# Layer-0 modulation chunks 2 and 3 moved to the elementwise path and interleaved with the qa, v and u projection weights, with an accumulating DMA for one sum and a different scratch for the v squares

A Trainium2 kernel in Tile, reviewed for correctness before it was run.

## The reference

~~~python
import jax, jax.numpy as jnp
from jax import lax
import numpy as np
D_MODEL = 1024
BATCH = 1
SEQ = 128
DEPTH = 2
DEC_BATCH = 1
DEC_SEQ = 512
PAST_LEN = 128
GRID_W = 64
N_AB = (DEPTH + 1) // 2
N_C = DEPTH // 2
MLA_HEADS = 8
QK_NOPE_DIM = 64
QK_ROPE_DIM = 32
V_HEAD_DIM = 64
Q_LORA_RANK = 384
KV_LORA_RANK = 256
ROPE_BASE = 10000.0
ROPE_AXIS_DIM = QK_ROPE_DIM // 2
Q_BLOCK = 128
ATTN_SCALE = (QK_NOPE_DIM + QK_ROPE_DIM) ** -0.5
GMLP_GROUPS = 8
GMLP_CHUNK = 128
GMLP_WIDTH = D_MODEL // 2
GMLP_GROUP_DIM = GMLP_WIDTH // GMLP_GROUPS
QA_END = Q_LORA_RANK
KVA_END = QA_END + KV_LORA_RANK
KPE_END = KVA_END + QK_ROPE_DIM
IN_AB = KPE_END + 2 * GMLP_WIDTH
MIX_AB = MLA_HEADS * V_HEAD_DIM + GMLP_WIDTH
POOL_WINDOWS = (2, 4, 8, 16)
POOL_GROUP_DIM = D_MODEL // len(POOL_WINDOWS)
D_FF = 4 * D_MODEL
N_MOD = 6
EPS = 1e-6
kernel_name = 'hybrid_mla_gmlp_pool_diffusion_step'
def rms_norm(x, g):
    x32 = x.astype(jnp.float32)
    y = x32 * lax.rsqrt(jnp.mean(x32 * x32, axis=-1, keepdims=True) + EPS)
    return (y * g.astype(jnp.float32)).astype(x.dtype)
def axial_angles(n_tokens):
    rows = n_tokens // GRID_W
    row = jnp.repeat(jnp.arange(rows), GRID_W).astype(jnp.float32)
    col = jnp.tile(jnp.arange(GRID_W), rows).astype(jnp.float32)
    inv = ROPE_BASE ** (-jnp.arange(0, ROPE_AXIS_DIM, 2, dtype=jnp.float32) / ROPE_AXIS_DIM)
    return jnp.stack([row[:, None] * inv, col[:, None] * inv], axis=1)
def apply_axial_rope(x, ang):
    B, T, H, _ = x.shape
    F = QK_ROPE_DIM // 4
    xr = x.reshape(B, T, H, 2, 2, F)
    x1, x2 = xr[..., 0, :], xr[..., 1, :]
    cos = jnp.cos(ang)[:, None].astype(x.dtype)
    sin = jnp.sin(ang)[:, None].astype(x.dtype)
    out = jnp.stack([x1 * cos - x2 * sin, x2 * cos + x1 * sin], axis=-2)
    return out.reshape(x.shape)
def mla_attention(q_nope, q_pe, k_nope, k_pe, v):
    B, T, H, _ = q_nope.shape
    nb = T // Q_BLOCK
    qn = q_nope.reshape(B, nb, Q_BLOCK, H, QK_NOPE_DIM).swapaxes(0, 1)
    qp = q_pe.reshape(B, nb, Q_BLOCK, H, QK_ROPE_DIM).swapaxes(0, 1)
    def block(args):
        qn_b, qp_b = args
        s = (jnp.einsum('bqhd,bkhd->bhqk', qn_b, k_nope)
             + jnp.einsum('bqhd,bkd->bhqk', qp_b, k_pe))
        p = jax.nn.softmax(s.astype(jnp.float32) * ATTN_SCALE, axis=-1).astype(v.dtype)
        return jnp.einsum('bhqk,bkhd->bqhd', p, v)
    o = lax.map(block, (qn, qp))
    return o.swapaxes(0, 1).reshape(B, T, H * V_HEAD_DIM)
def chunk_gmlp(u, v, v_g, w_s, b_s):
    B, T, _ = v.shape
    vn = rms_norm(v, v_g).reshape(B, T // GMLP_CHUNK, GMLP_CHUNK, GMLP_GROUPS, GMLP_GROUP_DIM)
    s = jnp.einsum('gpq,bnqgc->bnpgc', w_s, vn) + b_s.T[:, :, None]
    return u * s.reshape(B, T, GMLP_WIDTH)
def mixer_ab(h, w_in, q_a_g, kv_a_g, w_q_b, w_kv_b, v_g, w_s, b_s, w_out, ang, ctx_ckv, ctx_kpe):
    B, T, _ = h.shape
    z = h @ w_in
    q_a, kv_a, k_pe = z[..., :QA_END], z[..., QA_END:KVA_END], z[..., KVA_END:KPE_END]
    uv = jax.nn.gelu(z[..., KPE_END:])
    q = (rms_norm(q_a, q_a_g) @ w_q_b).reshape(B, T, MLA_HEADS, QK_NOPE_DIM + QK_ROPE_DIM)
    q_nope, q_pe = q[..., :QK_NOPE_DIM], q[..., QK_NOPE_DIM:]
    c_kv = rms_norm(kv_a, kv_a_g)
    if ang is None:
        keys_ckv, keys_kpe = c_kv, k_pe
    else:
        q_pe = apply_axial_rope(q_pe, ang)
        k_pe_rot = apply_axial_rope(k_pe[:, :, None, :], ang)[:, :, 0, :]
        keys_ckv = jnp.concatenate([ctx_ckv, c_kv], axis=1)
        keys_kpe = jnp.concatenate([ctx_kpe, k_pe_rot], axis=1)
    L = keys_ckv.shape[1]
    kv = (keys_ckv @ w_kv_b).reshape(B, L, MLA_HEADS, QK_NOPE_DIM + V_HEAD_DIM)
    k_nope, v = kv[..., :QK_NOPE_DIM], kv[..., QK_NOPE_DIM:]
    attn = mla_attention(q_nope, q_pe, k_nope, keys_kpe, v)
    gm = chunk_gmlp(uv[..., :GMLP_WIDTH], uv[..., GMLP_WIDTH:], v_g, w_s, b_s)
    out = jnp.concatenate([attn, gm], axis=-1) @ w_out
    return out, c_kv, k_pe
def pool_mixer(h, w_pool, scale):
    B, T, _ = h.shape
    h32 = h.astype(jnp.float32)
    cs = jnp.concatenate([jnp.zeros_like(h32[:, :1]), jnp.cumsum(h32, axis=1)], axis=1)
    t = jnp.arange(T)
    outs = []
    for gi, w in enumerate(POOL_WINDOWS):
        sl = slice(gi * POOL_GROUP_DIM, (gi + 1) * POOL_GROUP_DIM)
        start = jnp.clip(t - w // 2, 0, T)
        end = jnp.clip(t + w // 2, 0, T)
        cnt = (end - start).astype(jnp.float32)[None, :, None]
        mean = (cs[:, end, sl] - cs[:, start, sl]) / cnt
        outs.append((mean - h32[..., sl]).astype(h.dtype) @ w_pool[gi])
    return jnp.concatenate(outs, axis=-1) * scale
def squared_relu_mlp(h, w1, w2):
    a = jax.nn.relu(h @ w1)
    return (a * a) @ w2
def trunk(x, cond, ang, ctx_ckv, ctx_kpe, w_mod, b_mod, norm1_g, norm2_g, w_in_ab, q_a_g, kv_a_g,
          w_q_b, w_kv_b, gmlp_v_g, w_spatial, b_spatial, w_out_ab, w_pool, pool_scale,
          w_ff1, w_ff2, final_g):
    ckv_list, kpe_list = [], []
    for l in range(DEPTH):
        mod = (jax.nn.silu(cond) @ w_mod[l] + b_mod[l]).reshape(-1, 1, N_MOD * D_MODEL)
        sh1, sc1, g1, sh2, sc2, g2 = jnp.split(mod, N_MOD, axis=-1)
        h = rms_norm(x, norm1_g[l]) * (1 + sc1) + sh1
        if l % 2 == 0:
            i = l // 2
            c_ckv = None if ang is None else ctx_ckv[:, i]
            c_kpe = None if ang is None else ctx_kpe[:, i]
            mix, ckv, kpe = mixer_ab(h, w_in_ab[i], q_a_g[i], kv_a_g[i], w_q_b[i], w_kv_b[i],
                                     gmlp_v_g[i], w_spatial[i], b_spatial[i], w_out_ab[i],
                                     ang, c_ckv, c_kpe)
            if ang is None:
                ckv_list.append(ckv)
                kpe_list.append(kpe)
        else:
            mix = pool_mixer(h, w_pool[l // 2], pool_scale[l // 2])
        x = x + g1 * mix
        h = rms_norm(x, norm2_g[l]) * (1 + sc2) + sh2
        x = x + g2 * squared_relu_mlp(h, w_ff1[l], w_ff2[l])
    return rms_norm(x, final_g), ckv_list, kpe_list
def setup_inputs(seed: int = 0) -> dict:
    key = jax.random.key(seed)
    ks = jax.random.split(key, 26)
    f32 = jnp.float32
    def nrm(k, shape, scale):
        return jax.random.normal(k, shape, f32) * scale
    def gain(k, shape):
        return 1.0 + 0.02 * jax.random.normal(k, shape, f32)
    D = D_MODEL
    return {
        'x_prompt': nrm(ks[0], (BATCH, SEQ, D), 1.0),
        'x_sample': nrm(ks[1], (DEC_BATCH, DEC_SEQ, D), 1.0),
        'cache_ckv': nrm(ks[2], (DEC_BATCH, N_AB, PAST_LEN, KV_LORA_RANK), 1.0),
        'cache_kpe': nrm(ks[3], (DEC_BATCH, N_AB, PAST_LEN, QK_ROPE_DIM), 1.0),
        'c': nrm(ks[4], (DEC_BATCH, D), 1.0),
        'c_ctx': nrm(ks[5], (D,), 1.0),
        'w_mod': nrm(ks[6], (DEPTH, D, N_MOD * D), 0.5 * D ** -0.5),
        'b_mod': nrm(ks[7], (DEPTH, N_MOD * D), 0.02),
        'norm1_g': gain(ks[8], (DEPTH, D)),
        'norm2_g': gain(ks[9], (DEPTH, D)),
        'w_in_ab': nrm(ks[10], (N_AB, D, IN_AB), D ** -0.5),
        'q_a_g': gain(ks[11], (N_AB, Q_LORA_RANK)),
        'kv_a_g': gain(ks[12], (N_AB, KV_LORA_RANK)),
        'w_q_b': nrm(ks[13], (N_AB, Q_LORA_RANK, MLA_HEADS * (QK_NOPE_DIM + QK_ROPE_DIM)), Q_LORA_RANK ** -0.5),
        'w_kv_b': nrm(ks[14], (N_AB, KV_LORA_RANK, MLA_HEADS * (QK_NOPE_DIM + V_HEAD_DIM)), KV_LORA_RANK ** -0.5),
        'gmlp_v_g': gain(ks[15], (N_AB, GMLP_WIDTH)),
        'w_spatial': nrm(ks[16], (N_AB, GMLP_GROUPS, GMLP_CHUNK, GMLP_CHUNK), GMLP_CHUNK ** -0.5),
        'b_spatial': gain(ks[17], (N_AB, GMLP_GROUPS, GMLP_CHUNK)),
        'w_out_ab': nrm(ks[18], (N_AB, MIX_AB, D), MIX_AB ** -0.5),
        'w_pool': nrm(ks[19], (N_C, len(POOL_WINDOWS), POOL_GROUP_DIM, POOL_GROUP_DIM), POOL_GROUP_DIM ** -0.5),
        'pool_scale': gain(ks[20], (N_C, D)),
        'w_ff1': nrm(ks[21], (DEPTH, D, D_FF), D ** -0.5),
        'w_ff2': nrm(ks[22], (DEPTH, D_FF, D), D_FF ** -0.5),
        'final_g': gain(ks[23], (D,)),
    }
def reference(x_prompt, x_sample, cache_ckv, cache_kpe, c, c_ctx, w_mod, b_mod, norm1_g, norm2_g,
              w_in_ab, q_a_g, kv_a_g, w_q_b, w_kv_b, gmlp_v_g, w_spatial, b_spatial, w_out_ab,
              w_pool, pool_scale, w_ff1, w_ff2, final_g):
    y_prompt, ckv_list, kpe_list = trunk(
        x_prompt, c_ctx, None, None, None, w_mod, b_mod, norm1_g, norm2_g, w_in_ab, q_a_g, kv_a_g,
        w_q_b, w_kv_b, gmlp_v_g, w_spatial, b_spatial, w_out_ab, w_pool, pool_scale,
        w_ff1, w_ff2, final_g)
    new_ckv = jnp.stack(ckv_list, axis=1)
    new_kpe = jnp.stack(kpe_list, axis=1)
    ang = axial_angles(x_sample.shape[1])
    y_sample, _, _ = trunk(
        x_sample, c, ang, cache_ckv, cache_kpe, w_mod, b_mod, norm1_g, norm2_g, w_in_ab, q_a_g, kv_a_g,
        w_q_b, w_kv_b, gmlp_v_g, w_spatial, b_spatial, w_out_ab, w_pool, pool_scale,
        w_ff1, w_ff2, final_g)
    return (y_prompt, y_sample, new_ckv, new_kpe)
_first_inputs = setup_inputs
def setup_inputs(seed=0):
    import zlib
    import numpy as np
    out = dict(_first_inputs(seed))
    spreads = {}
    factors = {'cache_ckv': 8.0,
     'cache_kpe': 8.0,
     'norm1_g': 3.017,
     'norm2_g': 21.001,
     'q_a_g': 27.112,
     'kv_a_g': 26.987,
     'gmlp_v_g': 94.52,
     'b_spatial': 98.148,
     'pool_scale': 151.017,
     'final_g': 24.822}
    for name, (base, spread) in spreads.items():
        noise = np.random.default_rng([zlib.crc32(name.encode()), seed]).standard_normal(out[name].shape)
        drawn = base * np.exp(spread * noise) if base else spread * noise
        out[name] = __import__('jax').numpy.asarray(drawn.astype(out[name].dtype))
    for name, factor in factors.items():
        out[name] = (out[name] * factor).astype(out[name].dtype)
    return out
_narrow_inputs = setup_inputs
def setup_inputs(seed=0):
    out = dict(_narrow_inputs(seed))
    wider = {'gmlp_v_g': 3.53, 'b_spatial': 3.49, 'pool_scale': 6.18, 'final_g': 3.27}
    for name, times in wider.items():
        mean = out[name].mean()
        out[name] = (mean + times * (out[name] - mean)).astype(out[name].dtype)
    return out
_drawn_inputs = setup_inputs
def setup_inputs(seed=0):
    import zlib
    import numpy as np
    out = dict(_drawn_inputs(seed))
    spreads = {}
    factors = {}
    for name, (base, spread) in spreads.items():
        noise = np.random.default_rng([zlib.crc32(name.encode()), seed]).standard_normal(out[name].shape)
        drawn = base * np.exp(spread * noise) if base else spread * noise
        out[name] = __import__('jax').numpy.asarray(drawn.astype(out[name].dtype))
    for name, factor in factors.items():
        out[name] = (out[name] * factor).astype(out[name].dtype)
    return out
~~~

## The kernel before

This version passed the check below.

Parts that the change does not touch are left out, as marked.

~~~python
from contextlib import ExitStack
import numpy as np
import concourse.bass as bass
import concourse.tile as tile
from concourse import mybir
from concourse._compat import with_exitstack
from concourse.masks import make_identity
F32 = mybir.dt.float32
F32R = mybir.dt.float32r
AF = mybir.ActivationFunctionType
ALU = mybir.AluOpType
AX = mybir.AxisListType
PSUM = bass.MemoryType.PSUM
DRAM = bass.MemoryType.DRAM
D = 1024
KD = D // 128
NS, NP = 512, 128
T = NS + NP
NT = T // 128
NH = 8
NOPE, ROPE, VD = 64, 32, 64
RQ, RKV = 384, 256
GW = 512
FF = 4096
FB = 4
NFB = FF // (128 * FB)
PAST = 128
NKEY = PAST + T
EPS = 1e-6
EARLY = 2
EARLY_AT = 0
WO_J = 3
WO_N = 6
WO_B = 3
WO_P = (1, 3, 5, 7)
WO_D = ((0, 6), (6, 2)), ((0, 2), (2, 2), (4, 2), (6, 2))
SCALE = float((NOPE + ROPE) ** -0.5)
PAD = 8
HW = 344
RAWB = 5
POOL_AT = 6
FSTEP = (2, 0, 2, 1, 1, 1, 1, 1)
ZPOOL = 2
FIRST = True
YOUT = (
# ... lines 46 to 48 left out
FPOOL = (0,)
MID = {6: (2, 1, 0, 3)}
WIDE = (1, 2), (4, 4)
NLAST = 1
LAST_N = 6
LAST_K = (4, 5)
STEPS = (4,) * 8
TURNS = '11w', 'w', '10', 'w01', '0w1', '01110', '11W11', '1', 'w0101', 'w1', '', '1', '', '11111', '111', '', '0w'
VM_LAG = 3, 4
AHEAD = (4, 4), (1, 1, 1, 1, 1, 1, 2)
SPLIT = 3
SLOW = "ws", "wkv"
VM_AT = 11, 64
KV_LAG = 1
KV_AT = {0: 0, 2: 1, 4: 3, 6: 5, 7: 7}
UK = 192
QSTEP = 1, 1, 1, 1, 1, 1, 1, 1
ZSTEP = {'v': (2, 2, 2, 2, 2, 2, 2, 2), 'u': (2, 2, 2, 2, 2, 2, 2, 2)}
UCP = 1
MODS = (), (), ()
VLATE = 2
VPOOL = 3, 4
U_ROWS = tuple((k, 2) for k in range(0, KD, 2))
NKV = RKV + ROPE + UK
IN = RQ + RKV + ROPE + 2 * GW
def segs(c):
    out = []
    if c[0] < NS:
        out.append((c[0], min(c[1], NS), 0))
    if c[1] > NS:
        out.append((max(c[0], NS), c[1], 1))
    return out
def run_gen(g):
# ... lines 82 to 88 left out
class Background:
    def __init__(self):
        self.q = []
    def add(self, g):
        self.q.append(g)
    def step(self, n=1):
        while n > 0 and self.q:
            try:
                if next(self.q[0]) == "stop":
                    return
                n -= 1
# ... lines 100 to 104 left out
class Slots:
    def __init__(self, pools):
        self.free = [p for p, n in pools for _ in range(n)]
    def take(self, shape, dtype):
        p = self.free.pop(0)
        return p, p.tile(shape, dtype, tag="w", name="w")
class Weights:
    def __init__(self, nc, raw):
        self.nc, self.raw = nc, raw
        self.items, self.loaded, self.done = [], 0, 0
        self.raw_live, self.raw_cap, self.tiles, self.of = 0, RAWB, {}, {}
        self.raws = {}
        self.slots = None
        self.caps = {}
        self.lo = nc.vector
        self.own = {}
        self.hold = None
        self.slow = ()
        self.later, self.skip = [], False
        self.keep, self.second = {}, None
        self.lag, self.lagging = [], False
    def add(self, key, loads, size, use=None):
        self.items.append((key, loads, size, use))
    def full(self, key):
        return not self.slots.free and not (key[0] == "w1s" and self.second)
# ... lines 130 to 140 left out
    def loads(self):
        while self.loaded < len(self.items):
            key, loads, size, use = self.items[self.loaded]
            self.raw_cap = self.caps.get(key, self.raw_cap)
            if self.raw_live + len(loads) > self.raw_cap:
                return
            ts = []
            for src, shape in loads:
                t = self.raw.tile([128, 1024], F32, tag="raw", name="raw")
# ... lines 150 to 153 left out
                self.nc.sync.dma_start(out=v, in_=src)
                ts.append(t)
            self.raw_live += len(loads)
            self.raws[self.loaded] = ts
            self.loaded += 1
    def pump(self, n=1):
        if self.skip:
            self.skip = False
            return
        while n > 0 and self.done < len(self.items):
            self.lows()
            key, loads, size, use = self.items[self.done]
            own = self.own.get(key)
            if (use is None or key[0] == "w1s") and own is None and self.full(key) or key == self.hold:
                return
            self.loads()
# ... lines 170 to 172 left out
            if use is None:
# ... lines 174 to 179 left out
                self.nc.scalar.activation(out=hi, in_=r, func=AF.Copy)
                eng = self.nc.gpsimd if key[0] in self.slow else self.lo
                if eng is None:
                    self.nc.scalar.activation(out=lo, in_=hi.bitcast(F32), func=AF.Copy, scale=-1.0)
                    src, shape = loads[0]
                    if len(shape) == 2:
                        lo = lo.rearrange("p (k n) -> p k n", k=shape[0])
                    self.nc.gpsimd.dma_start(out=lo, in_=src, accum_op=ALU.add)
                else:
                    self.lag.append(
                        lambda: eng.tensor_tensor(out=lo, in0=r, in1=hi.bitcast(F32), op=ALU.subtract)
                    )
# ... lines 192 to 205 left out
            n_raw = self.keep.pop(key, len(loads))
            self.lag.append(lambda: self.used(n_raw))
            if not self.lagging:
                self.lows()
# ... lines 210 to 222 left out
    def need(self, key):
        while key not in self.tiles:
            self.skip = False
            d = self.done
            self.pump(1)
            assert self.done > d, (key, self.items[self.done][0])
            self.lows()
        if self.lag and key == self.items[self.done - 1][0]:
            self.lows()
        return self.tiles[key]
    def free(self, key):
        del self.tiles[key]
        if key in self.of:
            p = self.of.pop(key)
            if isinstance(p, tuple):
                p, users, o = p
                users[0] -= 1
                if users[0] or o == 0:
                    return
            self.slots.free.append(p)
@with_exitstack
def body(ctx, tc, a):
# ... lines 245 to 250 left out
    def pool(name, bufs, side=None, space=None):
# ... lines 252 to 257 left out
        p = s.enter_context(tc.tile_pool(name=name, bufs=bufs, **kw))
# ... lines 259 to 261 left out
    xp, s_xp = pool("xp", 2)
    rawp, s_raw = pool("rawp", RAWB)
    sc, s_sc = pool("sc", 5)
    dr, s_dr = pool("dr", 1, space=DRAM)
    psa, s_psa = pool("psa", 1, space=PSUM)
# ... lines 267 to 271 left out
    NV = a["vecs"].shape[1]
    vecs = const.tile([128, NV], F32, name="vecs")
    cvec = const.tile([128, KD, 2], F32, name="cvec")
    nc.scalar.dma_start(out=cvec, in_=a["cvec"])
    nc.scalar.dma_start(out=vecs, in_=a["vecs"])
    ident = const.tile([128, 128], F32, name="ident")
    make_identity(nc, ident)
    ones = const.tile([128, 1], F32, name="ones")
    nc.gpsimd.memset(ones, 1.0)
    eps = const.tile([128, 1], F32, name="eps")
    nc.gpsimd.memset(eps, EPS)
    V = {}
    o = 0
# ... lines 285 to 291 left out
    sl = const.tile([128, KD, 2], F32, name="sl")
# ... lines 293 to 295 left out
    cs = const.tile([128, KD, 32], F32, name="cs")
    nc.gpsimd.memset(cs, 0.0)
    vec.tensor_tensor(out=cs[:, :, 0:2], in0=cvec, in1=sl, op=ALU.mult)
    modc = {}
    mod_ps = {}
    def mod_use(l, g, k):
        def use(ts):
            if k == 0:
                mod_ps[l, g] = psa.tile([128, 512], F32, tag="mod", name="mod_ps")
# ... lines 305 to 314 left out
            if k == KD - 1:
                row = sc.tile([128, 512], F32, tag="modrow", name="modrow", bufs=1)
                vec.tensor_copy(row, mod_ps.pop((l, g)))
                mods_due.append(lambda: mod_end(l, g, row))
        return use
    mods_due = []
    def mod_end(l, g, row):
        pt = psa.tile([128, 4, 4, 32], F32, tag="mod", name="mod_pt")
# ... lines 323 to 326 left out
        m = const.tile([128, 4, 4, 2], F32, name=f"mod{l}{g}")
# ... lines 328 to 335 left out
    def mod_done(l, j, m):
        modc[l, j] = m
        if j == 1 or j == 4:
            gain = V["n1" if j == 1 else "n2", l]
            s = const.tile([128, 8, 2], F32, name=f"s{l}{j}")
# ... lines 341 to 345 left out
        if l == 1 and j == 2:
            gp = const.tile([128, 8, 2], F32, name="gp")
# ... lines 348 to 352 left out
    sel = const.tile([128, 2], F32, name="sel")
    b1 = const.tile([128, KD], F32, name="b1")
    mod0_ps = psa.tile([128, 512], F32, tag="mod", name="mod0_ps")
    mod0_row = sc.tile([128, 512], F32, tag="modrow", name="mod0_row", bufs=1)
    dummy = const.tile([128, 1], F32, name="dummy")
    sh0 = const.tile([128, KD, 2], F32, name="sh0")
    s0 = const.tile([128, KD, 2], F32, name="s0")
# ... lines 360 to 376 left out
    def mod0_cols(f, p):
# ... lines 378 to 386 left out
        )
    def add_mod(l, g, ks=range(KD)):
        for k in ks:
            w = a["w_mod"][l, k * 128:(k + 1) * 128, :]
            st.add(
                ("mod", l, g, k),
                [(w[:, g * 2048 + h * 1024:g * 2048 + (h + 1) * 1024], (1024,)) for h in range(2)],
                0,
                mod_use(l, g, k),
            )
    one = cs.rearrange("p k n -> p (k n)")[:, 31:63]
    nc.gpsimd.memset(one[:, 0:1], 1.0)
    def vmod_use(l, j, k):
        def use(ts):
            if k == 0:
                mod_ps[l, j] = [rawp.tile([128, 1024], F32, tag="raw", name=f"acc{c}") for c in range(2)]
            acc, raw = mod_ps[l, j], ts[0]
            w = [cs[:, k, c:c + 1] for c in range(2)]
            if k == 0:
                vec.tensor_scalar(out=acc[0], in0=raw, scalar1=w[0], scalar2=None, op0=ALU.mult)
            else:
                vec.scalar_tensor_tensor(out=acc[0], in0=raw, scalar=w[0], in1=acc[0], op0=ALU.mult, op1=ALU.add)
            if k == KD - 1:
                st.later += [[VM_LAG[0], lambda: vmod_sum(l, j)], [VM_LAG[1], lambda: vmod_end(l, j)]]
            def rest():
                act(out=raw if k else acc[1], in_=raw, func=AF.Copy, scale=w[1])
                if k:
                    nc.gpsimd.tensor_tensor(out=acc[1], in0=acc[1], in1=raw, op=ALU.add)
            return rest
        return use
    def vmod_sum(l, j):
        acc = mod_ps.pop((l, j))
        ps = psa.tile([128, 512], F32, tag="mod", name="mod_ps")
        for q in range(4):
            mm(
                ps[32 * q:32 * q + 32, :], lhsT=one, rhs=acc[q % 2][:, 512 * (q // 2):512 * (q // 2) + 512],
                start=True, stop=True, tile_position=(0, 32 * q),
            )
        row = sc.tile([128, 512], F32, tag="modrow", name="modrow", bufs=1)
        vec.tensor_copy(row, ps)
        mod_ps[l, j] = row
    def vmod_end(l, j):
        row = mod_ps.pop((l, j))
        pt = psa.tile([128, 4, 4, 32], F32, tag="mod", name="vmod_pt")
        for i in range(4):
            nc.tensor.transpose(pt[:, i, :, :].rearrange("p q n -> p (q n)"), row[:, tok(i)], ident)
        m = const.tile([128, 8, 2], F32, name=f"mod{l}{j}")
        for h in range(2):
            b = V["b_mod", l][:, 8 * j + 4 * h:8 * j + 4 * h + 4]
            vec.tensor_tensor(
                out=m[:, 4 * h:4 * h + 4, :], in0=pt[:, :, 2 * h:2 * h + 2, 0],
                in1=b.unsqueeze(2).to_broadcast([128, 4, 2]), op=ALU.add,
            )
        mod_done(l, j, m)
    def vmods(l):
        for j in range(6):
            for k in range(KD):
                w = a["w_mod"][l, k * 128:(k + 1) * 128, j * 1024:(j + 1) * 1024]
                yield ("mod", l, j, k), [(w, (1024,))], 0, vmod_use(l, j, k)
            yield None
    def tok(t):
        return slice(t * 128, (t + 1) * 128)
    def rows(w, k0, nk, c0, n):
        return w[k0 * 128:(k0 + nk) * 128, c0:c0 + n].rearrange("(k p) n -> p k n", p=128)
    w_in = a["w_in"]
    kv_k = {0: 1, 1: 2, 3: 2, 5: 2, 7: 1}
    for f in range(KD):
        st.add(("mod0", f), [(a["w_m0"][f, h], (1024,)) for h in range(2)], 0, lambda ts, f=f: mod0_rows(ts, f))
        if f in KV_AT:
            k0 = KV_AT[f]
            nk = kv_k[k0]
            st.add(("kv", k0), [(rows(w_in, k0, nk, RQ, NKV), (nk, NKV))], nk * NKV)
    for k in range(0, KD, 2):
        st.add(("qa", k), [(rows(w_in, k, 2, 0, RQ), (2, RQ))], 2 * RQ)
    for k in range(0, KD, 2):
        st.add(("v", k), [(rows(w_in, k, 2, IN - GW, GW), (2, GW))], 1024)
    for k, n in U_ROWS:
        st.add(("u", k), [(rows(w_in, k, n, RQ + NKV, GW - UK), (n, GW - UK))], n * (GW - UK))
    for k in range(3):
        st.add(("wq", k), [(a["w_qx"][k * 128:(k + 1) * 128, :], (1024,))], 1024)
    st.add(("ws",), [(a["w_sp"], (1024,))], 1024)
    for k in range(2):
        st.add(("wkv", k), [(a["w_kvx"][k * 128:(k + 1) * 128, :], (1024,))], 1024)
    add_mod(0, 1)
    add_mod(0, 2)
    st.hold = ("mod", 0, 1, 0)
    wo_k = (0, 4, 1, 5, 2, 6, 7, 3)
    for k in wo_k:
        st.add(("wo", k), [(a["w_out"][k * 128:(k + 1) * 128, :], (1024,))], 1024)
    W1 = set()
    def add_w1(l, b):
        k = 0
        while k < KD:
            n = 1 if (l, b) == (0, 0) and k < 4 else 2
            W1.add(("w1", l, b, k))
            st.add(("w1", l, b, k), [(rows(a["w_ff1"][l], k, n, b * 512, 512), (n, 512))], n * 512)
            k += n
    def w1s_use(l, b, p, i):
        def use(ts):
# ... lines 486 to 492 left out
            todo = {0: (g0, f0, g0, ALU.subtract), 1: (g0, g1, g0, ALU.subtract), 2: (f0, g0, f0, ALU.add),
                    4: (g0, f1, g0, ALU.subtract)}.get(i)
            def lows():
                vec.tensor_tensor(out=w[:, 1], in0=src, in1=w[:, 0].bitcast(F32), op=ALU.subtract)
                if todo:
                    vec.tensor_tensor(out=todo[0], in0=todo[1], in1=todo[2], op=todo[3])
            st.lag.append(lows)
        return use
    fast = {}
# ... lines 502 to 516 left out
    add_w1(0, 0)
    vm = vmods(1)
    for b in range(1, NFB + 1):
        n0 = len(st.items)
        if b < NFB:
            add_w1(0, b)
        add_w2(0, b - 1)
        ws, st.items[n0:] = st.items[n0:], []
        for i, w in enumerate(ws):
            st.items.append(w)
            v = next(vm, None) if VM_AT[0] <= 8 * b + i < VM_AT[1] else None
            if v:
                st.items.append(v)
                st.caps.setdefault(v[0], RAWB - 2)
    add_w1(1, 0)
    add_w1(1, 1)
# ... lines 533 to 536 left out
    def new_x():
        hs = [xp.tile([128, 4, T], F32, tag="X", name=f"x{i}") for i in range(2)]
# ... lines 539 to 544 left out
    ssx = const.tile([128, NT], F32, name="ssx")
    wkv_t = [right0.tile([128, 2, 1024], F32R, name=f"wkv{k}") for k in range(2)]
    tq = right.tile([128, 2, T], F32, name="tq")
    junk = tq.rearrange("p a t -> p (a t)")[:, 0:1024]
    xr = right.tile([128, KD, T], F32, tag="vn", name="xr")
    xts = xr.rearrange("p k t -> p (k t)").rearrange("p (t n) -> p t n", t=NT)
    for t in range(NT):
        xt = xts[:, t, :]
        nc.sync.dma_start(out=xt, in_=a["x"][tok(t), :])
        act(out=junk, in_=xt, func=AF.Square, accum_out=ssx[:, t:t + 1])
        for q in range(2):
            pt = psp.tile([128, 4, 128], F32, tag="z", name="xt_ps")
# ... lines 557 to 560 left out
    def rsqrt_cols(ss, n, dim, nm, scale=1.0):
        y, t, v = (sc.tile([128, 8], F32, tag="m", name=nm + i, bufs=10)[:, 0:n] for i in "ytv")
# ... lines 563 to 571 left out
    def subtiles(c):
        n = c[1] - c[0]
        out = [(o, 0) for o in range(0, n - 127, 128)]
        if n % 128:
            out.append((n - 128, 128 - n % 128))
        return out
    def spread(R, y, c):
# ... lines 579 to 583 left out
    class Norm:
        n_made = 0
        def __init__(self, x, c, eng=None, first=0):
            self.x, self.c, self.n = x, c, c[1] - c[0]
            self.eng = eng or nc.gpsimd
            self.wait, self.pairs = [], None
            self.first = first
# ... lines 591 to 593 left out
            self.psum = lambda: psa.tile([128, 512], F32, tag="a", name="R_ps")
        def new(self, nm):
            return sc.tile([128, 328], F32, tag="n", name=nm)[:, 0:self.n]
        def square(self, k):
            if self.pairs is None:
                q = self.new("sq")
            else:
                if self.seen % 2 == 0:
                    self.pairs.append(new_hc("sq").bitcast(F32))
                q = self.pairs[-1][:, self.seen % 2, 0:self.n]
            act(out=q, in_=self.x[k][:, self.c[0]:self.c[1]], func=AF.Square)
            self.add()
            self.seen += 1
            if self.seen == 1:
                self.acc = q
            elif self.seen <= KD - NLAST:
                self.wait.append(q)
                if self.eng is nc.gpsimd or self.seen <= self.first:
                    self.add()
            else:
                self.last.append(q)
        def add(self):
            eng = nc.gpsimd if self.seen <= self.first else self.eng
            for q in self.wait:
                eng.tensor_tensor(out=self.acc, in0=self.acc, in1=q, op=ALU.add)
            self.wait = []
        def rest(self):
# ... lines 621 to 625 left out
            for j, (o, _) in enumerate(sub):
                for i, q in enumerate([self.acc] + self.last):
                    mm(cols[:, j:j + 1], lhsT=q[:, o:o + 128], rhs=ones, start=(i == 0), stop=(i == len(self.last)))
            y = rsqrt_cols(cols, len(sub), D, self.nm)
# ... lines 630 to 633 left out
    def new_hc(nm):
        return hp.tile([128, 2, HW], F32R, tag="h", name=nm)
    def new_h(nm):
        return hp.tile([128, T], F32R, tag="h", name=nm)
    def norm_h(N, s, sh, H):
# ... lines 639 to 641 left out
        for k in range(KD + 1):
            if k < KD:
                t = N.new("ht")
                ts.append(t)
                H.append(new_hc(f"h{k}"))
                for c0, c1, m in segs(c):
                    v = slice(c0 - c[0], c1 - c[0])
# ... lines 649 to 672 left out
    Rx = psa.tile([128, 512], F32, tag="a", name="Rx_ps")
    spread(Rx, rx, (0, NS))
    misc = psp.tile([128, 512], F32, tag="z", name="misc_ps")
    spread(misc[:, 0:NP], rx[:, 4:], (NS, T))
    H = [(new_h(f"hh{k}"), new_h(f"hl{k}")) for k in range(KD)]
# ... lines 678 to 699 left out
    def z_block(nm, items, n, pre=None):
        ps = [psp.tile([128, 512], F32, tag="z", name=f"{nm}_ps") for _ in range(NT)]
        for k0, nk in items:
# ... lines 703 to 710 left out
                        (H[k][0][:, tok(t)], H[k][1][:, tok(t)]),
                        (w[:, 0, o:o + n], w[:, 1, o:o + n]),
                        k == 0,
                        k == KD - 1,
                    )
                    if t == 2:
                        bg.step(ZSTEP[nm][k])
            st.free((nm, k0))
            if k0 != items[-1][0]:
                st.pump(2)
        return ps
    gkv = right.tile([128, RKV], F32, name="gkv")
    kcs = right.tile([128, 2, NS // 128, ROPE], F32, name="kcs")
    kpe = right.tile([128, 6, ROPE], F32, name="kpe")
    ps_kv = [psp.tile([128, 512], F32, tag="z", name="kv_ps") for _ in range(NT)]
    def kv_step(k):
        k0 = max(j for j in kv_k if j <= k)
        w = st.need(("kv", k0))
        n = NKV
# ... lines 730 to 757 left out
    kvt = right.tile([128, 6 * (RKV + 128) + NT * UK], F32, tag="vn", name="kvt")
# ... lines 759 to 761 left out
    xs = dr.tile([128, KD, T], F32, name="xs")
# ... lines 763 to 765 left out
    gv = right.tile([128, GW], F32, name="gv")
# ... lines 767 to 775 left out
    sskv = const.tile([128, NT], F32, name="sskv")
    def kv_post():
        nc.sync.dma_start(out=a["new_kpe"], in_=kpe[:, NT, :])
        rot = sc.tile([128, 328], F32, tag="n", name="rot")[:, 0:256].rearrange("p (a t f) -> p a t f", a=2, t=4)
# ... lines 780 to 786 left out
        for i in range(4):
            nc.gpsimd.tensor_copy(kvt[:, :, RKV + i * ROPE:RKV + (i + 1) * ROPE], kpe)
        for t in range(NT):
            junk = sc.tile([128, 328], F32, tag="n", name="junk")
            act(out=junk[:, 0:RKV], in_=kvt[:, 1 + t, 0:RKV], func=AF.Square, accum_out=sskv[:, t:t + 1])
        yield
        rkv = rsqrt_cols(sskv, NT, RKV, "rkv")
        yield
        for t in range(NT):
            v = kvt[:, 1 + t, 0:RKV]
            vec.scalar_tensor_tensor(out=v, in0=v, scalar=rkv[:, t:t + 1], in1=gkv, op0=ALU.mult, op1=ALU.mult)
        nc.gpsimd.dma_start(out=a["new_ckv"], in_=kvt[:, NT, 0:RKV])
        yield
        yield
        yield
    ckvT = [right0.tile([128, 3, NKEY], F32R, name=f"ckvT{i}") for i in range(2)]
    def ckv_post():
        for j in range(6):
            p = psa.tile([128, 3, 128], F32, tag=("a", "mod")[j % 2], name="ckvT_ps")
# ... lines 806 to 813 left out
    qaT = [right.tile([128, 3, T], F32R, name=f"qaT{i}") for i in range(2)]
    ps_qa = {(m, c): psp.tile([128, 512], F32, tag="z", name="qa_ps") for m in range(3) for c in C0}
    for k0 in range(0, KD, 2):
        w = st.need(("qa", k0))
        for k in (k0, k0 + 1):
            o = (k - k0) * RQ
            for m in range(3):
# ... lines 821 to 823 left out
                        (w[:, 0, o + m * 128:o + (m + 1) * 128], w[:, 1, o + m * 128:o + (m + 1) * 128]),
                        (H[k][0][:, c[0]:c[1]], H[k][1][:, c[0]:c[1]]),
                        k == 0,
                        k == KD - 1,
                    )
                if m != 1:
                    bg.step()
        st.free(("qa", k0))
        if k0 < KD - 2:
            st.pump(2)
    bg.drain()
    ug = [xp.tile([128, NT, GW], F32, tag="X", name=f"ug{i}") for i in range(2)]
    ssq = ug[0].rearrange("p t n -> p (t n)")[:, 0:T]
    qs = ug[1].rearrange("p t n -> p (t n)")[:, 0:3 * T].rearrange("p (m n) -> p m n", m=3)
    for m in range(3):
        for c in C0:
            dst, p = qs[:, m, c[0]:c[1]], ps_qa[m, c][:, 0:c[1] - c[0]]
            if c is C0[0]:
                act(out=dst, in_=p, func=AF.Copy)
            else:
                vec.tensor_copy(dst, p)
    def qa_post():
        for m in range(3):
            g = V["q_a_g"][:, m:m + 1]
            act(out=qaT[0][:, m, :], in_=qs[:, m, :], func=AF.Copy, scale=g)
            if m:
                act(out=xsq, in_=qs[:, m, :], func=AF.Square)
                nc.gpsimd.tensor_tensor(out=ssq, in0=ssq, in1=xsq, op=ALU.add)
            else:
                act(out=ssq, in_=qs[:, m, :], func=AF.Square)
            vec.scalar_tensor_tensor(
                out=qaT[1][:, m, :], in0=qs[:, m, :], scalar=g, in1=qaT[0][:, m, :].bitcast(F32),
# ... lines 856 to 859 left out
        p = psa.tile([128, 512], F32, tag="a", name="ssq_ps")
# ... lines 861 to 864 left out
        for c, j0 in (((0, NS), 0), ((NS, T), 4)):
            R = psa.tile([128, 512], F32, tag="a", name="Rq_ps")[:, 0:c[1] - c[0]]
# ... lines 867 to 870 left out
            yield "stop"
    xsq = ug[0].rearrange("p t n -> p (t n)")[:, T:2 * T]
    bg.add(qa_post())
    ps_v = z_block("v", [(k, 2) for k in range(0, KD, 2)], GW)
    bg.drain()
    ssv = const.tile([128, NT], F32, name="ssv")
    for t in range(NT):
        act(out=ug[1][:, t, :], in_=ps_v[t], func=AF.Gelu_apprx_tanh)
    act(out=ug[0][:, :, 0:UK], in_=u0, func=AF.Gelu_apprx_tanh)
    vn = right.tile([128, 2, NT, GW], F32R, tag="vn", name="vn")
    def v_post():
        for t in range(NT):
            junk = sc.tile([128, 512], F32, tag="modrow", name="junk5", bufs=1)
            act(out=junk, in_=ug[1][:, t, :], func=AF.Square, accum_out=ssv[:, t:t + 1])
            yield
        rv_ = rsqrt_cols(ssv, NT, GW, "rv")
        yield
        for t in range(NT):
            if t == VLATE:
                act(out=dummy, in_=eps, func=AF.Gelu_apprx_tanh)
                yield "late"
            v = ug[1][:, t, :]
            vec.scalar_tensor_tensor(out=v, in0=v, scalar=rv_[:, t:t + 1], in1=gv, op0=ALU.mult, op1=ALU.mult)
            hi, lo = vn[:, 0, t, :], vn[:, 1, t, :]
            act(out=hi, in_=v, func=AF.Copy)
            (nc.gpsimd if t in VPOOL else vec).tensor_tensor(out=lo, in0=v, in1=hi.bitcast(F32), op=ALU.subtract)
            yield
    vp = v_post()
    bg.add(until(vp, "late"))
    ps_u = z_block("u", U_ROWS, GW - UK)
    for t in range(NT):
        if t < UCP:
            vec.tensor_copy(ug[0][:, t, UK:GW], ps_u[t][:, 0:GW - UK])
        else:
            act(out=ug[0][:, t, UK:GW], in_=ps_u[t][:, 0:GW - UK], func=AF.Gelu_apprx_tanh)
    if UCP:
        act(out=ug[0][:, 0:UCP, UK:GW], in_=ug[0][:, 0:UCP, UK:GW], func=AF.Gelu_apprx_tanh)
    bg.drain()
    bg.add(vp)
# ... lines 910 to 914 left out
    for h in range(NH):
        q = (new_h(f"qh{h}"), new_h(f"ql{h}"))
        Q.append(q)
        for c in C0:
            n = c[1] - c[0]
            p = psp.tile([128, 512], F32, tag="z", name="q_ps")[:, 0:n]
# ... lines 921 to 929 left out
            t = sc.tile([128, 328], F32, tag="n", name="qt")[:, 0:n]
# ... lines 931 to 940 left out
    wkv = [st.need(("wkv", k)) for k in range(2)]
    st.hold = "wo", wo_k[0]
    ws = st.need(("ws",))
    for g in range(8):
        p = psp.tile([128, NT, 64], F32, tag="z", name="gm_ps")
        mm3(
            p,
            (ws[:, 0, tok(g)], ws[:, 1, tok(g)]),
            (vn[:, 0, :, g * 64:(g + 1) * 64], vn[:, 1, :, g * 64:(g + 1) * 64]),
            True,
            True,
        )
        u = ug[0][:, :, g * 64:(g + 1) * 64]
        vec.scalar_tensor_tensor(out=u, in0=p, scalar=V["b_s"][:, g:g + 1], in1=u, op0=ALU.add, op1=ALU.mult)
        if g in MODS[0]:
# ... lines 956 to 960 left out
    kT = [kvp.tile([128, NH, NKEY], F32R, name=f"kT{i}") for i in range(2)]
    vv = kvp.tile([128, 6, NH, VD], F32, name="vv")
    for i in range(2):
        ev = kT[i].rearrange("p (a b) n -> p a b n", b=2)
        nc.gpsimd.dma_start(
            out=ev[64:128, :, 0, :], in_=ckvT[i][64:128, 2, :].unsqueeze(1).to_broadcast([64, NH // 2, NKEY])
        )
        nc.gpsimd.dma_start(
            out=ev[0:64, :, 1, :], in_=ckvT[i][0:64, 2, :].unsqueeze(1).to_broadcast([64, NH // 2, NKEY])
        )
    for hp_ in range(NH // 2):
        for c0 in (0, 384):
            p = psp.tile([128, 512], F32, tag="z", name="kT_ps")[:, 0:384]
# ... lines 974 to 982 left out
            for e in range(2):
                r = slice(64 * e, 64 * e + 64)
                hi, lo = (t[r, 2 * hp_ + e, c0:c0 + 384] for t in kT)
                act(out=hi, in_=p[r, :], func=AF.Copy)
                now.append((lo, p[r, :], hi))
            late(*now)
            if hp_ * 2 + c0 // 384 in MODS[1]:
                st.pump()
    for j in range(6):
        p = psp.tile([128, 512], F32, tag="z", name="v_ps")
# ... lines 993 to 1014 left out
    PT = [at.tile([128, 4, 5, 128], F32, name="PT0"), xp.tile([128, 4, 5, 128], F32, tag="X", name="PT1")]
    PTp = rawp.tile([128, 2, 128], F32, tag="raw", name="PTp")
    O, G = {}, {}
# ... lines 1018 to 1021 left out
    def scores(i):
# ... lines 1023 to 1025 left out
        ps = ps_s.tile([128, 2, 512], F32, tag="s", name="s_ps")
# ... lines 1027 to 1045 left out
    def maxima(i):
# ... lines 1047 to 1050 left out
        m = sc.tile([128, 8], F32, tag="m", name="m", bufs=10)
# ... lines 1052 to 1058 left out
    def exps(i):
# ... lines 1060 to 1063 left out
        P = at.tile([128, 5 * 128], F32, tag="P", name="P", bufs=4)
        if kind == "s":
            act(
                out=P.rearrange("p (a b) -> p a b", a=2), in_=v, func=AF.Exp, bias=m[:, 0:1],
                accum_out=m[:, 2:3],
            )
        else:
            for e in range(2):
                act(
                    out=P[:, e * 128:(e + 1) * 128], in_=v[:, e, :], func=AF.Exp, bias=m[:, e:e + 1],
                    accum_out=m[:, 2 + e:3 + e],
                )
        cell[i] = (P, m)
    def scale(i):
# ... lines 1078 to 1084 left out
        for e in range(n):
            Pe = P[:, e * w:(e + 1) * w]
            nc.gpsimd.tensor_scalar(
                out=Pe, in0=Pe, scalar1=m[:, 4 + e:5 + e], scalar2=1.0, op0=ALU.mult, op1=ALU.mult
            )
# ... lines 1090 to 1094 left out
    def t_bank():
        if st.items[st.done][0][0] == "mod":
            return ps_t.tile([128, 512], F32, tag="t", name="t_ps")
        n_t[0] += 1
        if n_t[0] % 3:
            return ps_t.tile([128, 512], F32, tag="t", name="t_ps")
        return psa.tile([128, 512], F32, tag="mod", name="t_ps")
    def transposes(i):
        kind, h, t = steps[i]
        todo = []
        if kind == "s":
            P = cell.pop(i)[0]
            part = PT[h % 2].rearrange("p t j n -> p (t j n)")
            for j in range(5):
# ... lines 1109 to 1112 left out
                if b % 4 == 3:
                    v = slice((b - 3) * 128, (b + 1) * 128)
                    todo.append((part[:, v], cell["pt"]))
            return todo
        pt = t_bank()
        if kind == "p":
            P = cell.pop(i)[0]
            for e in range(2):
                nc.tensor.transpose(pt[:, tok(e)], P[:, tok(e)], ident)
            todo.append((PTp, pt[:, 0:256].rearrange("p (j n) -> p j n", j=2)))
        else:
            G[h] = [new_hc(f"g{h}{ci}") for ci in range(2)]
            p2 = t_bank()
            for j in range(NT):
                dst = pt[:, tok(j)] if j < 3 else p2[:, tok(j - 3)]
                nc.tensor.transpose(dst, ug[0][:, j, h * 128:(h + 1) * 128], ident)
            late = []
            for src, c0, c1 in ((pt, 0, 384), (p2, 384, T)):
                for ci, c in enumerate(C0):
                    a0, a1 = max(c0, c[0]), min(c1, c[1])
                    if a0 < a1:
                        hi, lo = (G[h][ci][:, i_, a0 - c[0]:a1 - c[0]] for i_ in range(2))
                        late.append((hi, lo, src[:, a0 - c0:a1 - c0]))
            cell["late"] = late
        return todo
# ... lines 1138 to 1145 left out
    def heads_out(p_, ps, t0, n):
        o = out_tiles(p_)
        los = []
        for ci, c in enumerate(C0):
            a0, a1 = max(t0, c[0]), min(t0 + n, c[1])
            if a0 < a1:
                src = ps[:, a0 - t0:a1 - t0]
                hi, lo = (o[ci][:, j, a0 - c[0]:a1 - c[0]] for j in range(2))
                act(out=hi, in_=src, func=AF.Copy)
                los.append((hi, lo, src))
        return lows_of(los)
    def values(i, now):
        kind, h, t = steps[i]
        if kind == "s" and h % 2 and t == 3:
            ps = psa.tile([128, 512], F32, tag="a", name="o_ps")
# ... lines 1161 to 1168 left out
        elif kind == "g":
            ps = psa.tile([128, 512], F32, tag="mod" if h == NH // 2 - 1 else "a", name="op_ps")
# ... lines 1171 to 1178 left out
    WO_AT = n_st + EARLY_AT
# ... lines 1180 to 1221 left out
    for k in range(4):
        st.own["w1", 0, 0, k] = lambda: fa.tile([128, 2, 512], F32R, tag="aa", name="w1h")
# ... lines 1224 to 1237 left out
    def bank(nm, n):
        return psm.tile([128, 512], F32, tag="m", name=nm)[:, 0:n]
    OG = [O[k] if k < 4 else G[k - 4] for k in range(8)]
    H = [[], []]
    for ci, c in enumerate(C0):
        n = c[1] - c[0]
        N = Norm(x, c)
# ... lines 1245 to 1269 left out
    def mlp(l, C, H, lead, CL, per_d, per_c, mid, tick=None, turn=None, seven=False):
        A = {}
# ... lines 1272 to 1288 left out
        def square_relu(b, f, pss):
            if (b, f) not in A:
                A[b, f] = fa.tile([128, 2, T], F32R, tag="aa", name="aa")
            aa = A[b, f]
            r = fr.tile([128, 2, 344], F32, tag="r", name="r").rearrange("p a n -> p (a n)")
# ... lines 1294 to 1320 left out
        B = {}
        def sums(k, where):
            n = C[0][1]
            q, s = (fr.tile([128, 2, HW], F32, tag="r", name=f"ts{i}")[:, :, 0:n] for i in range(2))
# ... lines 1325 to 1361 left out
        def up7(b, p):
# ... lines 1363 to 1380 left out
            for j in (f, g):
                A[b, j] = fa.tile([128, 2, T], F32R, tag="aa", name="aa")
                rs[j] = fr.tile([128, 2, HW], F32, tag="r", name="r").rearrange("p a n -> p (a n)")
            def new(nm):
                return sc.tile([128, 328], F32, tag="n", name=nm)[:, 0:n]
# ... lines 1386 to 1467 left out
        def room(k):
# ... lines 1469 to 1473 left out
            if k == 2:
                cell["room"] = [fa.tile([128, 2, T], F32R, tag="aa", name="room") for _ in range(3)]
# ... lines 1476 to 1573 left out
    cnt = const.tile([128, 4, 4, 8], F32, name="cnt")
    nc.gpsimd.dma_start(out=cnt, in_=a["cnt"])
    norms = {}
    G_ORDER, POOL_ORDER = (3, 2, 1, 0), (2, 1, 0, 3)
    HALO = 16
# ... lines 1579 to 1586 left out
    def pool_h(ci):
        N = norms[C0[ci]]
# ... lines 1589 to 1602 left out
    def keep():
        n = C0[0][1]
        row = sc.tile([128, 512], F32, tag="modrow", name="halo", bufs=1)
# ... lines 1606 to 1608 left out
    def next_h():
        for g in G_ORDER:
            hg[1, g] = fa.tile([128, 2, 344], F32, tag="aa", name=f"hh{g}")
# ... lines 1612 to 1614 left out
    def windows(ci, g, eng):
        c = C1[ci]
        W = 2 << g
        j0 = pcol(ci, c[0]) - W // 2
        L = pcol(ci, c[1] - 1) + W // 2 - j0
# ... lines 1620 to 1624 left out
        while w < W:
# ... lines 1626 to 1628 left out
            else:
                nxt = fr.tile([128, 2, 344], F32, tag="r", name="win")[:, :, 0:L]
# ... lines 1631 to 1634 left out
    def pool_diff(ci, g):
        c = C1[ci]
        W = 2 << g
        src = cell.pop(("win", g)) if g else None
        p0 = pcol(ci, c[0])
        L = pcol(ci, c[1] - 1) + 1 - p0
# ... lines 1641 to 1682 left out
    def final_tile(t, fg):
        y = rawp.tile([128, D], F32, tag="raw", name="y")
        ss = sc.tile([128, 8], F32, tag="m", name="ssy", bufs=10)
# ... lines 1686 to 1706 left out
    LT = (T // 128 - 2, T // 128 - 1)
    LB = ((0, 4), (4, 6), (6, 8))
    def last_tiles(d):
        if d == 0:
            cell["y"] = [rawp.tile([128, D], F32, tag="raw", name="y") for _ in LT]
            cell["yp"] = {}
            cell["ssl"] = sc.tile([128, 8], F32, tag="m", name="ssl", bufs=10)
        todo = {3: (0, 1), 4: (2, 3), 6: (4, 5), 7: (6, 7)}.get(d, ())
        ss = cell["ssl"].rearrange("p (t n) -> p t n", t=2)
        for k in todo:
            if k % 4 == 0:
                cell["yp"][k // 4] = [psa.tile([128, 512], F32, tag=g, name="y_ps") for g in ("a", "mod")]
            for i, t in enumerate(LT):
                nc.tensor.transpose(cell["yp"][k // 4][i][:, tok(k % 4)], x[k][:, tok(t)], ident)
            for n, (k0, k1) in enumerate(LB):
                if k != k1 - 1:
                    continue
                for i in range(2):
# ... lines 1725 to 1727 left out
                    if n < ZPOOL:
                        junk = fr.tile([128, 2, 344], F32, tag="r", name="junk6").rearrange("p a n -> p (a n)")
# ... lines 1730 to 1736 left out
    def last_out():
        ss = cell["ssl"].rearrange("p (t n) -> p t n", t=2)
        sums = sc.tile([128, 8], F32, tag="m", name="sums", bufs=10)[:, 0:2]
# ... lines 1740 to 1763 left out
    def final(c):
        if c[0] == 0:
            fg = rawp.tile([128, D], F32, tag="raw", name="fg")
# ... lines 1767 to 1773 left out
    def pool_mm(ci, N, gs=POOL_ORDER):
        c = C1[ci]
        p0 = pcol(ci, c[0])
        L = pcol(ci, c[1] - 1) + 1 - p0
# ... lines 1778 to 1789 left out
    N = {}
# ... lines 1791 to 1830 left out
    H = H1
# ... lines 1832 to 1880 left out
def kernel(**inputs):
# ... lines 1882 to 1923 left out
    for n in arrays:
        arrays[n] = np.ascontiguousarray(arrays[n])
        a[n] = nc.dram_tensor(n, arrays[n].shape, mybir.dt.from_np(arrays[n].dtype), kind="ExternalInput").ap()
    for n, shape in outs.items():
        a[n] = nc.dram_tensor(n, shape, F32, kind="ExternalOutput").ap()
# ... lines 1929 to 1939 left out
~~~

## The change

The first-layer modulation columns for chunks 2 and 3 used to be computed by fp32 matmuls (`add_mod(0, 1)`) around the start of attention. They now go through the `vmods` path, which scales each weight row block by the conditioning column and sums it. The items are placed between the qa, v and u weights, where the weight stream has room. The second partial sum is accumulated by a GpSimd-issued DMA instead of a GpSimd add. The v-norm squares are parked in `vn`, so that the single `modrow` buffer stays free for the modulation row.

~~~diff
--- before.py
+++ after.py
@@ -58,8 +58,9 @@
 AHEAD = (4, 4), (1, 1, 1, 1, 1, 1, 2)
 SPLIT = 3
 SLOW = "ws", "wkv"
 VM_AT = 11, 64
+VM_Z = {("qa", 0): 2, ("qa", 2): 2, ("qa", 4): 2, ("qa", 6): 2, ("v", 6): 2, ("u", 0): 2, ("u", 2): 2, ("u", 4): 2}
 KV_LAG = 1
 KV_AT = {0: 0, 2: 1, 4: 3, 6: 5, 7: 7}
 UK = 192
 QSTEP = 1, 1, 1, 1, 1, 1, 1, 1
@@ -410,9 +411,9 @@
                 st.later += [[VM_LAG[0], lambda: vmod_sum(l, j)], [VM_LAG[1], lambda: vmod_end(l, j)]]
             def rest():
                 act(out=raw if k else acc[1], in_=raw, func=AF.Copy, scale=w[1])
                 if k:
-                    nc.gpsimd.tensor_tensor(out=acc[1], in0=acc[1], in1=raw, op=ALU.add)
+                    nc.gpsimd.dma_start(out=acc[1], in_=raw, accum_op=ALU.add)
             return rest
         return use
     def vmod_sum(l, j):
         acc = mod_ps.pop((l, j))
@@ -437,13 +438,13 @@
                 out=m[:, 4 * h:4 * h + 4, :], in0=pt[:, :, 2 * h:2 * h + 2, 0],
                 in1=b.unsqueeze(2).to_broadcast([128, 4, 2]), op=ALU.add,
             )
         mod_done(l, j, m)
-    def vmods(l):
-        for j in range(6):
+    def vmods(l, js=range(6)):
+        for j in js:
             for k in range(KD):
                 w = a["w_mod"][l, k * 128:(k + 1) * 128, j * 1024:(j + 1) * 1024]
-                yield ("mod", l, j, k), [(w, (1024,))], 0, vmod_use(l, j, k)
+                yield ("vm", l, j, k), [(w, (1024,))], 0, vmod_use(l, j, k)
             yield None
     def tok(t):
         return slice(t * 128, (t + 1) * 128)
     def rows(w, k0, nk, c0, n):
@@ -455,22 +456,30 @@
         if f in KV_AT:
             k0 = KV_AT[f]
             nk = kv_k[k0]
             st.add(("kv", k0), [(rows(w_in, k0, nk, RQ, NKV), (nk, NKV))], nk * NKV)
+    vm = vmods(0, (2, 3))
+    def add_vm(key):
+        for _ in range(VM_Z.get(key, 0)):
+            v = next(vm) or next(vm)
+            st.items.append(v)
+            st.caps.setdefault(v[0], RAWB - 2)
     for k in range(0, KD, 2):
         st.add(("qa", k), [(rows(w_in, k, 2, 0, RQ), (2, RQ))], 2 * RQ)
+        add_vm(("qa", k))
     for k in range(0, KD, 2):
         st.add(("v", k), [(rows(w_in, k, 2, IN - GW, GW), (2, GW))], 1024)
+        add_vm(("v", k))
     for k, n in U_ROWS:
         st.add(("u", k), [(rows(w_in, k, n, RQ + NKV, GW - UK), (n, GW - UK))], n * (GW - UK))
+        add_vm(("u", k))
     for k in range(3):
         st.add(("wq", k), [(a["w_qx"][k * 128:(k + 1) * 128, :], (1024,))], 1024)
     st.add(("ws",), [(a["w_sp"], (1024,))], 1024)
     for k in range(2):
         st.add(("wkv", k), [(a["w_kvx"][k * 128:(k + 1) * 128, :], (1024,))], 1024)
-    add_mod(0, 1)
     add_mod(0, 2)
-    st.hold = ("mod", 0, 1, 0)
+    st.hold = ("mod", 0, 2, 0)
     wo_k = (0, 4, 1, 5, 2, 6, 7, 3)
     for k in wo_k:
         st.add(("wo", k), [(a["w_out"][k * 128:(k + 1) * 128, :], (1024,))], 1024)
     W1 = set()
@@ -716,9 +725,9 @@
                     if t == 2:
                         bg.step(ZSTEP[nm][k])
             st.free((nm, k0))
             if k0 != items[-1][0]:
-                st.pump(2)
+                st.pump(4)
         return ps
     gkv = right.tile([128, RKV], F32, name="gkv")
     kcs = right.tile([128, 2, NS // 128, ROPE], F32, name="kcs")
     kpe = right.tile([128, 6, ROPE], F32, name="kpe")
@@ -829,9 +838,9 @@
                 if m != 1:
                     bg.step()
         st.free(("qa", k0))
         if k0 < KD - 2:
-            st.pump(2)
+            st.pump(4)
     bg.drain()
     ug = [xp.tile([128, NT, GW], F32, tag="X", name=f"ug{i}") for i in range(2)]
     ssq = ug[0].rearrange("p t n -> p (t n)")[:, 0:T]
     qs = ug[1].rearrange("p t n -> p (t n)")[:, 0:3 * T].rearrange("p (m n) -> p m n", m=3)
@@ -879,10 +888,9 @@
     act(out=ug[0][:, :, 0:UK], in_=u0, func=AF.Gelu_apprx_tanh)
     vn = right.tile([128, 2, NT, GW], F32R, tag="vn", name="vn")
     def v_post():
         for t in range(NT):
-            junk = sc.tile([128, 512], F32, tag="modrow", name="junk5", bufs=1)
-            act(out=junk, in_=ug[1][:, t, :], func=AF.Square, accum_out=ssv[:, t:t + 1])
+            act(out=vn[:, 0, t, :], in_=ug[1][:, t, :], func=AF.Square, accum_out=ssv[:, t:t + 1])
             yield
         rv_ = rsqrt_cols(ssv, NT, GW, "rv")
         yield
         for t in range(NT):
~~~

## The check

The check is the build for the chip, then a run in the instruction-level simulator with its race detector on. The run must end, and the outputs must be finite and agree with the reference within bounds. The ways it can end:

A. it passes
B. a data race: two accesses to the same memory (SBUF, PSUM or DRAM) that nothing orders, a PSUM bank conflict among them
C. a semaphore race: a wait that different increments can meet, or an increment or clear that is not ordered with a wait and can change what the wait sees
D. deadlock or hang: instructions wait on each other for ever, whether the build finds the cycle, the simulator stops, or the run times out
E. NaN or inf turns up in an output or on the way
F. wrong values: finite, but they differ from the reference by more than the check allows
G. a read of memory that was never written or still holds another tile's data, or an access out of bounds
H. the build refuses the kernel: no space, an operand or instruction that the hardware rules do not allow, or a check of the builder such as low-precision accumulation
I. the chip stops the program with an error

## The review, before the run

**Item order.** `VM_Z` emits 8 + 2 + 6 = 16 items, which is exactly two chunks of `KD` = 8. `next(vm) or next(vm)` steps over the one `None` between the chunks. Columns `j * 1024` for j = 2, 3 are the columns 2048 to 4095 that `add_mod(0, 1)` covered. Rebinding `vm = vmods(1)` later is harmless, since every `add_vm` call has already run. Safe.

**Raw slots.** Each vm key sets the cap to `RAWB - 2` = 3, and the two `acc` tiles make 5 of 5. Chunk 2 ends at `("vm",0,2,7)`. With `VM_LAG = 3, 4`, its sum and end fall among the v items, before `("vm",0,3,0)` takes new accumulators. Chunk 3 ends before the first `mod` item. The two-load `mod` items still fit under a cap of 3. Safe, as far as the shown code tells.

**Accumulating DMA.** `dma_start(out=acc[1], in_=raw, accum_op=ALU.add)` is fp32 to fp32 and issued from GpSimd, where the Trainium skill's page "DMA: Bandwidth & Descriptors" places accumulation. Tile tracks `acc[1]` and `raw`, so successive accumulates, the `vmod_sum` read and the reuse of `raw` are ordered. Safe.

**`vn` as scratch.** `vn` shares its slot with `kvt`. The last `kvt` reader, the Gelu on `u0`, is emitted before `vn` is first written. The squares are overwritten later by `act(out=hi, in_=v, func=AF.Copy)`. `accum_out` is fp32. Safe.

**`modrow` and PSUM tag `mod`.** With `junk5` gone, nothing shown takes `modrow` between `vmod_sum` and `vmod_end`. `ckvT_ps` may alternate with `mod_ps`, but its evacuation does not depend on the later tile. The four `vmod_sum` matmuls write separate 32-partition quadrants. Safe.

**Constant tiles for the results: the least trusted place.** `vmod_end` allocates `const.tile([128, 8, 2], F32, name=f"mod{l}{j}")`. `mod_end` allocates `const.tile([128, 4, 4, 2], F32, name=f"mod{l}{g}")`. One suffix is a chunk index and the other is a group index.

Before the change the names were mod01 and mod02 from `mod_end`, and mod10 to mod15 from `vmod_end`, all distinct. Now `vmod_end(0, 2)` makes `mod02` and `vmod_end(0, 3)` makes `mod03`. `add_mod(0, 2)` is still present, so `mod_end(0, 2)` makes `mod02` again.

Neither call passes a tag, so the name serves as the tag. The code relies on that elsewhere: `kT{i}` and `wkv{k}` must be live together. The `const` line is not shown, but a constants pool would have one buffer per tag. The two `mod02` tiles then share one slot.

The first `mod02` is `modc[0, 2]`, the layer-0 attention gate. Its readers apply the gate to the out-projection, and the last of them need all attention outputs. The second `mod02` holds chunks 4 and 5. Its write must wait for all those gate readers.

That write is also what evacuates `mod_pt`, in the single `mod` PSUM buffer. `mod` items precede `wo` items in the stream, so `mod_end(0, 2)` should be emitted during attention. Once the `mod` items are done, `t_bank` sends every third transpose bank to `psa.tile(..., tag="mod", name="t_ps")`. The 32 sample steps alone make 160 transposes, or 40 banks. `op_ps` for the last gMLP step uses the same tag.

The cycle is:
- the second `mod02` write waits for the gate readers;
- the gate readers wait for the out-projection;
- the out-projection waits for the attention transposes;
- a transpose bank waits for `mod_pt`;
- `mod_pt` waits for the second `mod02` write.

Reordering ready work cannot break this. The build should report it as a slot deadlock. The only escapes are a `mods_due` drain placed after the out-projection, or more than one buffer in `const`; neither is likely.

**Numerics.** The same products are summed in another fp32 order. Safe.

Chances: A 14%, B 2%, C 1%, D 75%, E 1%, F 2%, G 2%, H 3%, I 0%.

Forecast: D.

## The result

The version deadlocked.

~~~text
DeadlockException: Deadlock detected!
Tile raw_2723 (needed by I-2724, InstDMACopy from kernel.py::155) is waiting for a slot of tag 'raw' (without tag= or offset=, a tile's tag is its name) of pool 'rawp' (bufs=5); all of that tag's slots are held by PTp_1807, raw_2043, raw_2045, raw_2072, raw_2074.
Tile mod02_2105 (needed by I-2106, InstTensorTensor from kernel.py::331) is waiting for a slot of tag 'mod02' (without tag= or offset=, a tile's tag is its name) of pool 'const' (bufs=1); all of that tag's slots are held by mod02_963.
Tile t_ps_2113 (needed by I-2117, InstMatmult from kernel.py::1136) is waiting for a slot of tag 'mod' of pool 'psa' (bufs=1); all of that tag's slots are held by mod_pt_2100.
If the tiles on a line above must be live at the same time, raise bufs= for their tag or give some of them another tag.
  line 1937, in kernel: with tile.TileContext(nc) as tc:
~~~

## The repair

A later version passed the same check. Against the failing version:

~~~diff
--- before.py
+++ after.py
@@ -195,19 +195,20 @@
             else:
                 rest = use(ts)
             self.done += 1
             for f in self.later:
                 f[0] -= 1
             self.flush(0)
             if rest:
                 self.skip = False
                 d = self.done
-                self.pump()
+                if self.done < len(self.items) and self.items[self.done][3] is None:
+                    self.pump()
                 rest()
                 self.skip = self.done > d
             n_raw = self.keep.pop(key, len(loads))
             self.lag.append(lambda: self.used(n_raw))
             if not self.lagging:
                 self.lows()
             n -= 1
     def lows(self):
         todo, self.lag = self.lag, []
@@ -425,19 +426,19 @@
             )
         row = sc.tile([128, 512], F32, tag="modrow", name="modrow", bufs=1)
         vec.tensor_copy(row, ps)
         mod_ps[l, j] = row
     def vmod_end(l, j):
         row = mod_ps.pop((l, j))
         pt = psa.tile([128, 4, 4, 32], F32, tag="mod", name="vmod_pt")
         for i in range(4):
             nc.tensor.transpose(pt[:, i, :, :].rearrange("p q n -> p (q n)"), row[:, tok(i)], ident)
-        m = const.tile([128, 8, 2], F32, name=f"mod{l}{j}")
+        m = const.tile([128, 8, 2], F32, name=f"vm{l}{j}")
         for h in range(2):
             b = V["b_mod", l][:, 8 * j + 4 * h:8 * j + 4 * h + 4]
             vec.tensor_tensor(
                 out=m[:, 4 * h:4 * h + 4, :], in0=pt[:, :, 2 * h:2 * h + 2, 0],
                 in1=b.unsqueeze(2).to_broadcast([128, 4, 2]), op=ALU.add,
             )
         mod_done(l, j, m)
     def vmods(l, js=range(6)):
         for j in js:
~~~

## Which parts matter

Each of these was run through the same check:

- only the part of the repair at lines 204 to 204 (from `self.pump()`) of the failing version: deadlocked, as before
- only the part of the repair at lines 434 to 434 (from `m = const.tile([128, 8, 2], F32, name=f"mod{l}{j}")`) of the failing version: read memory that it had not written, or went out of bounds ("RuntimeError: Attempt to read data for sbuf tensor acc1_581 (id: 80) accessed memory that's potentially conflicting with /   - raw_340 (line 150, id: 63) /   - raw_410 (line 150, id: 68)")

## Why

**The deadlock.** `vmod_end` made its result tile with `const.tile([128, 8, 2], F32, name=f"mod{l}{j}")`. `mod_end` uses `const.tile([128, 4, 4, 2], F32, name=f"mod{l}{g}")`. One suffix is a chunk index, the other a group index. Neither passes `tag=`, so the name is the tag.

Before the change the names were mod01 and mod02 from `mod_end`, and mod10 to mod15 from `vmod_end`. After it, `vmods(0, (2, 3))` makes mod02 and mod03, and the remaining `add_mod(0, 2)` makes mod02 again. The tool reports pool 'const' with bufs=1, so two live tiles share one slot.

In code order:
1. `vmod_end(0, 2)` writes `mod02_963`. This is chunk 2, the attention gate, and its readers come with the out-projection.
2. `mod_end(0, 2)` fills `mod_pt_2100` in the one 'mod' PSUM slot. Then I-2106 must write `mod02_2105` (chunks 4 and 5).
3. `t_bank` gives `t_ps_2113` the 'mod' tag. By the printed line numbers plus the diff's shift of 8, line 1136 is the transpose of `ug[0]` in the "g" branch, which fills `G`.
4. The out-projection reads `G` through `OG`, and the gate readers follow it.

So the later `mod02_2105` waits for `mod02_963`, whose readers stand behind `t_ps_2113`. That tile waits for `mod_pt_2100`, which the blocked write at step 2 was to evacuate. The gate readers and the `mod_pt` read are in left-out lines; the message and the reference fit them.

**The second fault, hidden behind it.** `VM_Z` puts two vm items in a row. In `pump`, an item's `rest` runs only after a nested `self.pump()`. When that nested call takes the next vm item, the next item's `rest` is emitted first. For the pair k = 0, 1 after `("qa", 0)`:
- k = 1 emits `dma_start(out=acc[1], in_=raw, accum_op=ALU.add)`;
- only then does k = 0 emit the ACTIVATE that was meant to write `acc[1]` first.

The DMA reads bytes that still belong to old raw tiles, which matches the message about `acc1_581` against `raw_340` and `raw_410`. The later write would also discard the k = 1 term. Layer 1's vm items are appended one after each w1/w2 item, so this order did not arise there.

**The repair.** Renaming to `f"vm{l}{j}"` gives the gate its own slot. Alone it removed all three deadlock lines and exposed the read of `acc1_581`. The guard around `self.pump()` nests only when the next item's `use` is None, so k = 0's `rest` precedes k = 1's. Alone it left the deadlock. Both parts are needed, and both cure their fault rather than silence a check.

The accumulating DMA, `VM_Z`, `st.pump(4)` and the `vn` scratch are unchanged in the version that passed. `VM_Z` makes the pairs adjacent, and the repair keeps it and changes the ordering rule. Restoring the GpSimd add instead of the DMA would leave the same wrong order (not run).

**Not settled.** The 'raw' line went away with the rename, so it is a consequence of the cycle. Which operations hold the four raw tiles is not shown.

## On a chip

The deadlock is found when the kernel is built, so no program reaches a chip. With the rename alone, the hidden second fault would do harm there: by the emission order in the code, the accumulating DMA would add onto leftover bytes, and the later write would drop the k = 1 term, giving a wrong gate; this rests on the code and was not run on a chip.

## The review in hindsight

The forecast was right. The deciding step was to list the names made by `vmod_end` and `mod_end` before and after the change, see `mod02` twice, and follow the waits through `mod_pt` and `t_bank` to the gate readers. The tool's 'mod02' and 't_ps' lines match that cycle.

There is a real flaw in the accumulating DMA paragraph: "Tile tracks `acc[1]` and `raw`, so successive accumulates, the `vmod_sum` read and the reuse of `raw` are ordered. Safe." It assumed that the accumulates are emitted in the order of k. For dependent accesses to the same tile, Tile keeps the order in which the code emits them, and that order was wrong.

The code showed it, partly in lines left out of the print before the run. `VM_Z` gives 2 per key, so vm items are adjacent. `pump` calls `self.pump()` before `rest()`. `rest` is where `acc[1]` is first written for k = 0 and accumulated for k = 1. Counting out the first pair would have found the read of unwritten memory that the rename alone exposed.

## What to carry to other kernels

When a change gives a helper new arguments, list every tile name it can now make and compare it with the names of other helpers in the same pool: without `tag=` or `offset=`, equal names share one tag's slots. When items move in a work queue, look for code that defers part of an item behind the next one, and trace two items of the same kind in a row. Dependency tracking keeps the emitted order of dependent accesses and cannot mend a wrong one. A deadlock found at build can hide a later fault, so check the rest of the change too.
